# A change to a kernel

A Trainium2 kernel in raw Bass. Each change is traced through the code before it is run; then its result is given, and at the end why.

## The inputs

From the reference program:

~~~python
D_MODEL = 1024
BATCH = 1
SEQ = 512
DEPTH = 1
CHUNK = 64
EPS = 1e-6
RWKV_HEAD = 64
RWKV_HEADS = 8
RWKV_WIDTH = RWKV_HEADS * RWKV_HEAD
DECAY_LORA = 64
ICLR_LORA = 64
GATE_LORA = 128
GN_EPS = 64e-5
MLSTM_HEADS = 4
MLSTM_DK = 64
MLSTM_DV = 128
MLSTM_QK = MLSTM_HEADS * MLSTM_DK
MLSTM_WIDTH = MLSTM_HEADS * MLSTM_DV
CONV_WIDTH = 4
GATE_SOFTCAP = 15.0
MIX_WIDTH = RWKV_WIDTH + MLSTM_WIDTH
RWKV_COLS = 3 * RWKV_WIDTH + DECAY_LORA + ICLR_LORA + GATE_LORA
MLSTM_COLS = 2 * MLSTM_QK + 2 * MLSTM_WIDTH + 2 * MLSTM_HEADS
IN_COLS = RWKV_COLS + MLSTM_COLS
N_GROUPS = 4
EXPERTS_PER_GROUP = 8
N_EXPERTS = N_GROUPS * EXPERTS_PER_GROUP
TOP_K = 2
D_EXPERT = 256
D_CONV = D_MODEL
CONV_WIDTH_2 = 31
SSM_EXPAND = 2
D_INNER = SSM_EXPAND * D_MODEL
HEAD_DIM = 64
N_SSM_HEADS = D_INNER // HEAD_DIM
D_STATE = 128
SSM_CONV_WIDTH = 4
D_XBC = D_INNER + 2 * N_GROUPS * D_STATE
D_FF = ((8 * D_MODEL // 3 + 255) // 256) * 256
NORM_EPS = 1e-6
LN_EPS = 1e-5
def setup_inputs(seed=0):
    out = dict(first_inputs(seed))
    for name, value in second_inputs(seed + 1).items():
        if name != "x":
            out[name + "_2"] = value
    return out
def setup_inputs(seed=0):
    import zlib
    import numpy as np
    out = dict(_drawn_inputs(seed))
    spreads = {}
    factors = {'ada_b': 4.462,
     'mix_norm_w': 7.935,
     'rwkv_w_up': 22.04,
     'rwkv_k_k': 200.0,
     'rwkv_k_a': 4.494,
     'rwkv_gn_w': 64.0,
     'rwkv_gn_b': 200.0,
     'mlstm_conv_b': 200.0,
     'mlstm_i_b': 64.0,
     'mlstm_hn_w': 64.0,
     'ffn_norm_w': 31.816,
     'moe_b_group': 64.0,
     'moe_b_router': 64.0,
     'b_ada_mix_2': 5.571,
     'conv_dw_b_2': 8.0,
     'conv_ln_w_2': 3.976,
     'conv_ln_b_2': 35.732,
     'ssm_conv_b_2': 8.0,
     'd_skip_2': 8.0,
     'ssm_norm_w_2': 3.068,
     'b_ada_ffn_2': 4.781,
     'rwkv_w0': 8.0,
     'mlstm_conv_w': 8.0,
     'mlstm_f_b': 8.0}
    for name, (base, spread) in spreads.items():
        noise = np.random.default_rng([zlib.crc32(name.encode()), seed]).standard_normal(out[name].shape)
        drawn = base * np.exp(spread * noise) if base else spread * noise
        out[name] = __import__('jax').numpy.asarray(drawn.astype(out[name].dtype))
    for name, factor in factors.items():
        out[name] = (out[name] * factor).astype(out[name].dtype)
    return out
~~~

## The kernel

This version passes the check below. Parts that the changes do not touch are left out, as marked.

~~~python
from contextlib import ExitStack
import numpy as np
import concourse.bass as bass
from concourse import mybir
ALU = mybir.AluOpType
ACT = mybir.ActivationFunctionType
F32 = mybir.dt.float32
F32R = mybir.dt.float32r
AX = mybir.AxisListType
P = 128
T = 512
D = 1024
KD = D // P
TT = T // P
RING = 6
MORE = 18
UNIT = 8 * P
PAD = 4
TP = T + PAD
RW = 4
R_TILES = 14
M_TILES = 12
C64 = 64
DECAY = float(np.exp(-0.5))
MH = 4
CAP = 15.0
NE = 32
PAIRS = NE // 2
PAIR_UNITS = 12
MOE_FIRST = 34
MOE_UNITS = PAIRS * PAIR_UNITS
CAP_E = 64
NG = 4
EG = 8
F_TILES = 22
TAPS = 31
# ... lines 37 to 48 left out
COL, NCOL = {}, 0
for _name, _n in COLUMNS:
    COL[_name] = NCOL
# ... lines 52 to 63 left out
SMA, NSMA = {}, 0
# ... lines 65 to 67 left out
MODS = 96
MOD_EARLY = 16
MOD_ARENA = 32
# ... lines 71 to 76 stand in the diff
    "moe_w0": ("v_turned", 4),
    "dt_done": ("moe_w0", 256),
    "moe_w1": ("gate_cols_done", 1),
# ... lines 80 to 110 left out
    "seg_exp": ("m_std", 4),
    "exp_acs": ("r_lora", 2),
    "group_square": ("rate", 4),
    "group_mean": ("r_a", 4),
# ... lines 115 to 120 stand in the diff
    "y_last": ("m_proj", 12),
    "bonus_b": ("r_proj", 14),
    "c_3_landed": ("columns_landed", 16),
    "mod_landed_out": ("consts_landed", 16),
# ... lines 125 to 181 left out
    "h_tok": ("gn_std", 4),
    "logits": ("w_t", 4),
    "group_arg": ("bv", 8),
# ... lines 185 to 190 stand in the diff
    "ffn_hi": ("ssm_hi", 16),
    "ffn_lo": ("ssm_lo", 16),
    "x_kept": ("h_stored0", 32),
# ... lines 194 to 212 left out
class Steps:
    def __init__(self, engine, semaphore):
        self.engine, self.semaphore, self.count = engine, semaphore, 0
    def mark(self, instruction):
        instruction.then_inc(self.semaphore, 1)
        self.count += 1
    def wait(self):
        self.engine.wait_ge(self.semaphore, self.count)
def two_block_program(nc, x_d, w_d, mod_w_d, c_d, col_d, con_d, sma_d, lora_d, combine_d, h_d, y_d, table_d, x_kept_d, out_d):
    with ExitStack() as ctx:
        signals = {}
        def S(name):
            while name in GOES_ON:
                name = GOES_ON[name][0]
            if name not in signals:
                signals[name] = ctx.enter_context(nc.semaphore(name))
            return signals[name]
        def at_count(name, n):
            semaphore = S(name)
            while name in GOES_ON:
                name, before = GOES_ON[name]
                n = n + before
            return semaphore, n
# ... lines 236 to 239 left out
        def halves(name, over, offset, *shape):
            return nc.alloc_sbuf_tensor_at(name, [P, *shape], F32R, offset=base[over] + 4 * offset)
        ring = sb("ring", [P, RING, UNIT])
        xT = sb("xT", [P, KD, T])
        hT = sb("hT", [P, KD, T])
        col = sb("col", [P, NCOL])
        con = sb("con", [P, NCON])
        sma = sb("sma", [P, NSMA])
        mod = sb("mod", [P, 96])
        late = sb("late", [P, 3, D])
        rstd = sb("rstd", [P, 2, T])
        gain = sb("gain", [P, 8])
# ... lines 252 to 256 left out
        AW = 29920
        arena = sb("arena", [P, AW])
        bank = [ctx.enter_context(nc.psum_tensor(f"bank{b}", [P, T], F32)) for b in range(8)]
        def area(offset, *shape):
            n = int(np.prod(shape))
            assert offset + n <= AW, (offset, n)
            v = arena[:, offset:offset + n]
            if len(shape) == 2:
                v = v.rearrange("p (a b) -> p a b", a=shape[0])
            if len(shape) == 3:
                v = v.rearrange("p (a b c) -> p a b c", a=shape[0], b=shape[1])
            return v
        def column(name, i=0, rows=P):
            return col[0:rows, COL[name] + i:COL[name] + i + 1]
        def constant(name, i=0, n=P, rows=P):
            return con[0:rows, CON[name] + i * n:CON[name] + i * n + n]
        def row_to_all(row, rows, lo=0):
# ... lines 274 to 278 left out
        ident, ones, head_ones = constant("ident"), constant("ones"), constant("head_ones")
# ... lines 280 to 282 left out
        silu_c = late[:, 0, :]
        LATE_SLOTS = [(0, late[:, 1, :], 128), (1, late[:, 2, :], 256), ("_a", arena[:, 0:D], 0), ("_b", arena[:, D:2 * D], 0)]
        OUT_SLOTS = [(0, late[:, 1, :], 224), (1, late[:, 2, :], 352), ("_out", arena[:, 8192:8192 + D], 0)]
        lora_up, g_up = late[:, 1, 0:512], late[:, 1, 512:D]
        router_b = sma[:, SMA["router_b"]:SMA["router_b"] + 36]
        hi_ring_1 = [halves("hi_ring_1a", "arena", 23656, UNIT), halves("hi_ring_1b", "arena", 27752, UNIT)]
        hi_ring_2 = halves("hi_ring_2", "arena", AW - 2 * UNIT, 2, UNIT)
# ... lines 290 to 297 stand in the diff
        ring_r = halves("lo_ring", "ring", 0, RING, UNIT)
        hT_r = halves("h_lo", "hT", 0, KD, T)
        mix_h_hi_r = halves("mix_h_hi", "xT", 0, KD, T)
        dt_lo_r = halves("dt_lo", "sma", SMA["dt"], 8, 32)
        dt_hi_r = ctx.enter_context(nc.sbuf_tensor("dt_hi", [P, 8, 32], F32R))
        m_proj = area(0, M_TILES, TP)
        r_proj = area(6192, R_TILES, TP)
# ... lines 305 to 315 left out
        m_small = area(29336, 64)
        mod_ring = area(19560, MOD_RING, D)
        y_mlstm = area(2064, 4, T)
        def x_in(t, lo=0, n=T):
            return r_proj[:, t, PAD + lo:PAD + lo + n]
        at = {}
# ... lines 322 to 328 left out
        def m_rows(row, lo=0, n=T):
# ... lines 330 to 578 left out
        silu_c2 = area(5152, D)
# ... lines 580 to 693 left out
            def beside(s):
                if s in (0, 2, 4, 6):
                    pairs("rp", s // 2, r_f)
                elif s >= 8:
                    i = (s - 8) // 4
                    turn(i + 1, (kk, b_in, k_f)[i], s % 4)
# ... lines 700 to 948 left out
                    dve.tensor_tensor(into[0].rearrange("p (h t) -> p h t", h=8), bank[at[(kind, q)]][:, :].rearrange("p (h t) -> p h t", h=8), m, ALU.mult).then_inc(S("pairs"), 1)
                else:
                    dve.tensor_tensor(four(into[0]), out[:, 0, :, :], m, ALU.mult)
                    dve.tensor_tensor(four(into[1]), out[:, 1, :, :], m, ALU.mult).then_inc(S("pairs"), 1)
# ... lines 953 to 1048 left out
        first, second = area(7656, TT, EG), area(7696, TT, EG)
        tiny = area(7736, 12 * TT)
        combine = area(7796, TT, NE)
# ... lines 1052 to 1256 left out
            dve.tensor_tensor(combine[:, :, :], picked[:, :, :], rank[:, :, :], ALU.add).then_inc(S("combine"), 1)
# ... lines 1258 to 1401 left out
        def dve_sparse(dve):
# ... lines 1403 to 1405 left out
            def weigh(p, par, stored):
                weight = table_w[:, 2 * p + 1:2 * p + 2] if isinstance(p, int) else table_w[:, bass.ds(p * 2 + 1, 1)]
# ... lines 1408 to 1453 left out
        SH = 8
        y_ssm = area(0, 16, T)
        conv_sig = area(8192, 2, T)
        conv_y = area(9280, KD, T)
# ... lines 1458 to 1488 left out
        DT, DTW, ACS = range(3)
        def ssm_col(which, tt, g):
            c = (which * TT + tt) * NE + SH * g
            return ssm_cols[:, c:c + SH]
        def channel(g, i):
# ... lines 1494 to 1500 stand in the diff
                    i = u // 2
                    if u % 2 == 0:
                        project(("conv_a", g, i), ("conv_y", 2 * (g * TAPS + TAPS - 1) + i + 1), h_tiles, None, None, 6 + i)
                    else:
                        project(("conv_b", g, i), ("conv_gate", 2 * g + i + 1), h_tiles, None, None)
# ... lines 1506 to 1557 left out
            def diag(g, j):
# ... lines 1559 to 1561 left out
                for tt in range(TT):
                    for o in range(2):
                        h = 2 * j + o
                        last = mm(out[64 * o:64 * o + 64, tt * P:tt * P + P], x_dt[:, tt, h * 64:h * 64 + 64], seg[(2 * n + o) % 4][:, tt * P:tt * P + P])
                        if tt == TT - 1:
# ... lines 1567 to 1580 stand in the diff
            for which, row in ((DT, row_dt), (DTW, row_dtw), (ACS, row_acs)):
                for tt in range(TT):
                    c = (which * TT + tt) * NE
                    mm(out[:, c:c + NE], row[0:NE, tt * P:tt * P + P], ident[0:NE, 0:NE])
            mm(out[:, 3 * P:4 * P], ones[0:NE, :], last_rows[0:NE, :]).then_inc(S("ssm_cols_done"), 1)
# ... lines 1586 to 1663 left out
            for n in range(KD):
                project(("g_ssm", n), ("sig", KD + n + 1), h_tiles, None, None)
                project(("ssm_out", n), ("merge_ssm", n + 1), ssm_tiles, "ssm_lo", list(range(1, 17)) if n == 0 else None)
# ... lines 1667 to 1675 stand in the diff
                    ready[0] += 1
            def after(*key):
                upper_through(at[("unit",) + key] + 1)
                act.wait_ge(*at_count("unit_done", at[("unit",) + key]))
# ... lines 1680 to 1722 left out
            def decays(g, j):
# ... lines 1724 to 1726 left out
                for o in range(2):
# ... lines 1728 to 1731 left out
                    for tt in range(TT):
                        last = act.activation(seg[m % 4][:, tt * P:tt * P + P], bank[at[("acs", m)]][:, tt * P:tt * P + P], ACT.Exp,
                                              bias=ssm_col(ACS, tt, g)[:, m % SH:m % SH + 1], scale=-1.0)
# ... lines 1735 to 1852 left out
        def dve_mix2(dve, steps, modulate, mod_bias):
# ... lines 1854 to 1874 left out
                            dve.scalar_tensor_tensor(conv_y[:, k, back:T], u[:, 0:T - back], w, conv_y[:, k, back:T], ALU.mult, ALU.add).then_inc(S("conv_y"), 1)
# ... lines 1876 to 1952 left out
            dve.tensor_copy(ident_r[:, :], ident).then_inc(S("later"), 1)
# ... lines 1954 to 1969 left out
            dve.tensor_tensor(row_dtw[0:NE, :], row_tmp[0:NE, :], row_dt[0:NE, :], ALU.mult).then_inc(S("rows"), 1)
# ... lines 1971 to 2062 left out
            dve.wait_ge(*at_count("mod", 5))
            for n in range(KD):
                dve.wait_ge(*at_count("unit_done", at[("unit", "w_out2", n)]))
                dve.scalar_tensor_tensor(xT[:, n, :], bank[at[("w_out2", n)]][:, :], mod[:, G_2 + n:G_2 + n + 1], xT[:, n, :],
                                         ALU.mult, ALU.add).then_inc(S("x_mix2"), 1)
        ffn_act = area(0, F_TILES, T)
        ffn_silu = area(11264, 2, T)
# ... lines 2070 to 2084 stand in the diff
                act.activation(ffn_hi_r[:, n, :], ffn_act[:, n, :], ACT.Copy).then_inc(S("ffn_hi"), 1)
            for n in range(F_TILES):
                act.wait_ge(*at_count("unit_done", at[("unit", "ffn_gate", n)]))
                if n >= 2:
                    act.wait_ge(*at_count("ffn_act", n - 1))
                act.activation(ffn_silu[:, n % 2, :], bank[at[("ffn_gate", n)]][:, :], ACT.Silu).then_inc(S("ffn_silu"), 1)
# ... lines 2091 to 2093 left out
        def dve_ffn2(dve, steps):
            def lower(n):
                dve.wait_ge(*at_count("ffn_hi", n + 1))
                dve.tensor_tensor(ffn_act_r[:, n, :], ffn_act[:, n, :], ffn_hi_r[:, n, :].bitcast(F32), ALU.subtract).then_inc(S("ffn_lo"), 1)
# ... lines 2098 to 2100 left out
                dve.tensor_tensor(ffn_act[:, n, :], ffn_silu[:, n % 2, :], bank[at[("ffn_up", n)]][:, :], ALU.mult).then_inc(S("ffn_act"), 1)
# ... lines 2102 to 2104 left out
            for n in range(KD):
                dve.wait_ge(*at_count("unit_done", at[("unit", "ffn_down", n)]))
                dve.scalar_tensor_tensor(xT[:, n, :], bank[at[("ffn_down", n)]][:, :], mod[:, G_3 + n:G_3 + n + 1], xT[:, n, :],
                                         ALU.mult, ALU.add).then_inc(S("x_ffn2"), 1)
        def act_square(act, name, k):
            act.activation(hT[:, k, :], xT[:, k, :], ACT.Square).then_inc(S(name + "_square"), 1)
        def act_std(act, name):
            act.wait_ge(*at_count(name + "_sum", 1))
            act.activation(rstd[:, 0, :], bank[at[(name, "sum")]][:, :], ACT.Sqrt, bias=column("eps_norm"), scale=1 / D).then_inc(S(name + "_std"), 1)
        def act_shift(act, name, shift):
# ... lines 2115 to 2121 stand in the diff
            dve.wait_ge(*at_count(name + "_std", 1))
            steps.mark(dve.reciprocal(rstd[:, 1, :], rstd[:, 0, :]))
            steps.wait()
            for k in range(KD):
                g = gain[:, k:k + 1] if scale is not None else column(weight, k)
# ... lines 2127 to 2146 stand in the diff
            def lower(u, done):
# ... lines 2148 to 2164 stand in the diff
                hi, w = hi_unit(u), ring[:, u % RING, :]
                pool.tensor_tensor(hi, w, column("zero").broadcast_to([P, UNIT]), ALU.add).then_inc(S("split_hi"), 1)
                pool.wait_ge(*at_count("split_hi", done))
                pool.tensor_tensor(ring_r[:, u % RING, :], w, hi.bitcast(F32), ALU.subtract).then_inc(S("split"), 1)
# ... lines 2169 to 2178 stand in the diff
            pool.wait_ge(*at_count("gates_hi", 1))
            pool.tensor_tensor(gates_lo_r[:, :, :], gates_w, gates_hi_r[:, :, :].bitcast(F32), ALU.subtract).then_inc(S("gates_lo"), 1)
# ... lines 2181 to 2187 stand in the diff
            def mm(out, lhsT, rhs, start=True, stop=True):
                return pe.matmul(out, lhsT, rhs, start=start, stop=stop, skip_group_check=True)
            def flip(out, x):
                return pe.matmul(out, x, ident, start=True, stop=True, is_transpose=True, skip_group_check=True)
            rotation = [8]
            def take(key, freed_by, b=None):
                if b is None:
                    b = turn[0] % rotation[0]
                    turn[0] = (b + 1) % rotation[0]
                if freed[b] is not None:
                    pe.wait_ge(*at_count(*freed[b]))
                freed[b] = freed_by
                at[key] = b
                return bank[b]
            def project_split(key, freed_by, rhs, ready, counts, b=None):
                out = None
                n = len(rhs)
                for u in range(-(-n // 8)):
                    w_hi, w_lo = (w.rearrange("p (k n) -> p k n", k=8) for w in (
                        hi_unit(unit[0]), ring_r[:, unit[0] % RING, :]))
                    unit[0] += 1
                    pe.wait_ge(*at_count("split", unit[0] - unsplit[0]))
                    if out is None:
                        out = take(key, freed_by, b)
                    for k in range(min(8, n - 8 * u)):
                        i = 8 * u + k
                        if counts:
                            pe.wait_ge(*(at_count(ready, counts[i]) if isinstance(counts[i], int) else at_count(*counts[i])))
                        hi, lo = rhs[i]
                        mm(out[:, :], w_hi[:, k, :], hi, i == 0, False)
                        mm(out[:, :], w_lo[:, k, :], hi, False, False)
# ... lines 2219 to 2237 stand in the diff
                for k in range(KD):
                    w_hi, w_lo = (w[:, k, 4 * i:4 * i + 4] for w in (gates_hi_r, gates_lo_r))
                    hi, lo = h_tiles[k]
                    mm(out[0:MH, :], w_hi, hi, k == 0, False)
# ... lines 2242 to 2261 left out
            r_tiles(11, 12, 13)
            pe_rwkv(pe, mm, flip, take)
# ... lines 2264 to 2282 stand in the diff
                if i < MOD_ARENA:
                    slot, into = i % MOD_RING, mod_ring[:, i % MOD_RING, :]
                    if i >= MOD_RING:
                        sp.wait_ge(*at_count("mod_used", i - MOD_RING + 1))
                elif i < MOD_LATE:
                    slot, into = 1, late[:, 2, :]
                    sp.wait_ge(*at_count("mod_used", i))
                elif i < MOD_OUT:
                    slot, into, _ = LATE_SLOTS[(i - MOD_LATE) % 4]
                    sp.wait_ge(*at_count("mod_used", max(MOD_LATE, i - 3)))
                else:
# ... lines 2294 to 2329 stand in the diff
            for i in range(MOD_ARENA + 5, MOD_LATE):
                load_mod(i)
# ... lines 2332 to 2335 left out
            sp.dma_start(silu_c2, c_d[1:2, :].broadcast_to([P, D])).then_inc(S("c_2_landed"), 16)
            sp.dma_start(x_flat, x_d).then_inc(S("x_landed"), 16)
# ... lines 2338 to 2393 left out
            with sp.Fori(out_units // RING + 9, rounds) as i:
                for u in range(RING):
                    sp.wait_ge(*at_count("unit_done", (i - 1) * RING + u + 1))
                    sp.dma_start(ring[:, u, :], w_d[i * RING + u]).then_inc(S(f"landed{u}"), 16)
            for u in range(total % RING):
                sp.wait_ge(*at_count("unit_done", (rounds - 1) * RING + u + 1))
                sp.dma_start(ring[:, u, :], w_d[rounds * RING + u]).then_inc(S(f"landed{u}"), 16)
            for k in range(KD):
                sp.wait_ge(*at_count("norm_out2_h", k + 1))
                sp.dma_start(out_d[:, k * T:k * T + T], hT[:, k, :]).then_inc(S("stored"), 16)
            sp.wait_ge(*at_count("stored", 16 * KD))
        @block.scalar
        def _(act):
# ... lines 2407 to 2424 stand in the diff
            act.wait_ge(*at_count("pads", 2))
            def r_tile(t):
                if M_TILES + t + 2 < in_units:
                    act_upper(act, M_TILES + t + 2)
                act.wait_ge(*at_count("unit_done", at[("unit", "r", t)]))
                act.activation(x_in(t), bank[at[("r", t)]][:, :], ACT.Copy).then_inc(S("r_proj"), 1)
# ... lines 2431 to 2453 left out
            act_shift(act, "norm_ffn", SH_F)
            act_moe(act, steps)
            for k in range(KD):
# ... lines 2457 to 2462 stand in the diff
                act_square(act, "norm_mix2", k)
            act_std(act, "norm_mix2")
# ... lines 2465 to 2473 left out
            for k in range(KD):
                act.wait_ge(*at_count("x_ffn2", k + 1))
                act_square(act, "norm_out2", k)
            act_std(act, "norm_out2")
# ... lines 2478 to 2486 stand in the diff
                        slot, landed, w = i % MOD_RING, 16 * (i // MOD_RING + 1), mod_ring[:, i % MOD_RING, :]
                    elif i < MOD_LATE:
                        slot, landed, w = 1, 16 * (MOD_ARENA // MOD_RING + i - MOD_ARENA + 1), late[:, 2, :]
                    elif i < MOD_OUT:
                        slot, w, before = LATE_SLOTS[(i - MOD_LATE) % 4]
                        landed = before + 16 * ((i - MOD_LATE) // 4 + 1)
                    else:
                        slot, w, before = OUT_SLOTS[(i - MOD_OUT) % 3]
                        landed = before + 16 * ((i - MOD_OUT) // 3 + 1)
# ... lines 2496 to 2513 stand in the diff
            dve_q_head(dve)
            dve_gate_cols(dve)
# ... lines 2516 to 2532 left out
            for t in range(11, R_TILES):
                dve_shift(dve, t)
                if t < 13:
                    modulate(27 + t, 28 + t)
            mod_bias(MOD_ARENA, MOD_LATE)
            dve_rwkv(dve, steps)
            dve.wait_ge(*at_count("mod", 2))
            dve.wait_ge(*at_count("x_landed", 32))
            for n in range(KD):
                dve.wait_ge(*at_count("unit_done", at[("unit", "w_out", n)]))
                dve.scalar_tensor_tensor(xT[:, n, :], bank[at[("w_out", n)]][:, :], mod[:, G_M + n:G_M + n + 1], xT[:, n, :],
                                         ALU.mult, ALU.add).then_inc(S("x_mix"), 1)
                modulate(MOD_LATE + 3 * n, MOD_LATE + 3 * n + 3)
            mod_bias(MOD_LATE, MOD_OUT)
            dve.wait_ge(*at_count("mod", 4))
            dve_norm(dve, steps, "norm_ffn", "ffn_norm_w", SC_F)
            dve_moe(dve, steps)
# ... lines 2550 to 2570 stand in the diff
            pool_moe(pool)
            pool.wait_ge(*at_count("smalls_landed", 32))
            pool.tensor_tensor(dt_hi_r[:, :, :], dt_w, column("zero").rearrange("p (a b) -> p a b", a=1).broadcast_to([P, KD, 32]), ALU.add).then_inc(S("dt_hi"), 1)
# ... lines 2574 to 2580 stand in the diff
    kt = k // P
    units = -(-kt // 8)
# ... lines 2583 to 2669 left out
    rows = lambda w: w.reshape(KD, P, -1).transpose(1, 0, 2).reshape(P, -1)
# ... lines 2671 to 2695 left out
    combine = nc.dram_tensor("combine_dram", (NE, T), F32, kind="Internal").ap()
# ... lines 2697 to 2704 left out
~~~

## The check

Each version is built for the chip and then run in the instruction-level simulator with its race detector on. The run must end, and the outputs must be finite and agree with the reference within bounds. A version can fail by a data race, a semaphore race, a deadlock, NaN or inf, wrong values, a read of memory that it has not written, or a refusal by the build. The simulator fills memory that was never written with NaN and refuses most reads of bytes that still belong to an earlier tile.

## Change 1, to the kernel above

~~~diff
--- before.py
+++ after.py
@@ -71,6 +71,7 @@
 MOD_LATE = 40
 MOD_OUT = 64
 MOD_RING = 4
+FIRST = 6
 SH_M, SC_M, G_M, SH_F, SC_F, G_F = (8 * i for i in range(6))
 SH_2, SC_2, G_2, SH_3, SC_3, G_3 = (48 + 8 * i for i in range(6))
 GOES_ON = {
@@ -115,6 +116,7 @@
     "group_gain": ("m_state", 3),
     "ln_log": ("smalls_landed", 32),
     "later": ("x_landed", 32),
+    "c_2_landed": ("x_landed_b", 16),
     "mod_landed_a": ("pads", 2),
     "mod_landed_b": ("gates_done", 2),
     "gn_scaled": ("gate_bias", 2),
@@ -185,6 +187,8 @@
     "second_arg": ("u", 8),
     "assigned": ("sa", 16),
     "totals": ("r_state_sum", 7),
+    "combine": ("split_first", 6),
+    "table_clear": ("ones", 1),
     "moe_up": ("y_raw", 8),
     "sparse_act": ("gn_centred", 4),
     "norm_ffn2_hi": ("norm_mix2_hi", 8),
@@ -290,8 +294,25 @@
         SPLIT_1 = M_TILES + R_TILES + KD
         IN_UNITS = 14 * NG
         MIX_UNITS = IN_UNITS + 2 * KD
+        MIX_FIRST = MOE_FIRST + MOE_UNITS
+        FFN_FIRST = MIX_FIRST + MIX_UNITS + 4 * KD
+        hi_start_2 = halves("hi_start_2", "arena", 22616, 2, UNIT)
+        hi_late = halves("hi_late", "late", D, UNIT)
+        hi_ffn = [hi_late[:, :], hi_ring_2[:, FFN_FIRST % 2, :], hi_ring_2[:, 1 - FFN_FIRST % 2, :]]
         def hi_unit(u):
-            return hi_ring_1[u % 2][:, :] if u < SPLIT_1 else hi_ring_2[:, u % 2, :]
+            if u < SPLIT_1:
+                return hi_ring_1[u % 2][:, :]
+            if u < MIX_FIRST + 2:
+                return hi_start_2[:, u - MIX_FIRST, :]
+            if u < FFN_FIRST:
+                return hi_ring_2[:, u % 2, :]
+            return hi_ffn[(u - FFN_FIRST) % 3]
+        first_w = area(6192, FIRST, UNIT)
+        first_lo_r = halves("first_lo", "arena", 6192, FIRST, UNIT)
+        first_hi_r = halves("first_hi", "arena", 13416, FIRST, UNIT)
+        early_ones = area(6192 + FIRST * UNIT, P)
+        def mod_column(i):
+            return i if i >= MOD_EARLY else (SC_M if i % 2 == 0 else SH_M) + i // 2
         in_h_hi_r = halves("in_h_hi", "xT", 0, KD, T)
         gates_lo_r = halves("gates_lo", "sma", SMA["gates"], 8, 8)
         gates_hi_r = ctx.enter_context(nc.sbuf_tensor("gates_hi", [P, 8, 8], F32R))
@@ -1494,7 +1515,7 @@
             return 4 * g + i if i < 4 else (16 if i == 4 else 20) + g
         def n_ssm_conv(g, r, tap):
             return 24 * g + 8 * (r // 2) + 2 * tap + r % 2 + 1
-        def pe_mix2(pe, mm, flip, take, project, rotation):
+        def pe_mix2(pe, mm, flip, take, project, project_both, norm_add, rotation):
             h_tiles = [(mix_h_hi_r[:, k, :], hT_r[:, k, :]) for k in range(KD)]
             def unit_in(g, u):
                 if u < 4:
@@ -1567,14 +1588,16 @@
                             last.then_inc(S("y_diag_done"), 1)
             pe.wait_ge(*at_count("dt_lo", 1))
             out = take(("dt",), ("dt_raw", 1))
-            for k in range(KD):
-                pe.wait_ge(*at_count("norm_mix2_h", k + 1))
+            def dt_rows(k):
                 hi, lo = h_tiles[k]
                 mm(out[0:NE, :], dt_hi_r[:, k, :], hi, k == 0, False)
                 mm(out[0:NE, :], dt_lo_r[:, k, :], hi, False, False)
                 last = mm(out[0:NE, :], dt_hi_r[:, k, :], lo, False, k == KD - 1)
-            last.then_inc(S("dt_done"), 1)
-            for u in range(8):
+                if k == KD - 1:
+                    last.then_inc(S("dt_done"), 1)
+            project_both([(("conv_a", 0, 0), ("conv_y", 2 * (TAPS - 1) + 1), 6), (("conv_b", 0, 0), ("conv_gate", 1), None)],
+                         h_tiles, "norm_mix2_h", dt_rows)
+            for u in range(2, 8):
                 unit_in(0, u)
             out = take(("ssm_cols",), ("ssm_cols", 2))
             pe.wait_ge(*at_count("rows", 2))
@@ -1667,9 +1690,14 @@
             merged_tiles = [(merged_hi_r[:, k, :], merged_r[k][:, :]) for k in range(KD)]
             for n in range(KD):
                 project(("w_out2", n), ("x_mix2", n + 1), merged_tiles, "merged_lo", list(range(1, KD + 1)) if n == 0 else None)
+                if n == 0:
+                    out = take(("norm_ffn2", "sum"), ("norm_ffn2_std", 1))
+                else:
+                    norm_add("norm_ffn2", out, n - 1)
+            norm_add("norm_ffn2", out, KD - 1)
         def act_mix2(act, steps):
             first = at["first_split"]
-            ready = [first]
+            ready = [first + 4]
             def upper_through(u):
                 while ready[0] <= min(u, first + MIX_UNITS - 1):
                     act_upper(act, ready[0])
@@ -2070,15 +2098,20 @@
         ffn_act_r = halves("ffn_act_lo", "arena", 0, F_TILES, T)
         ffn_hi_r = halves("ffn_act_hi", "arena", 12288, F_TILES, T)
         ffn_h_hi_r = halves("ffn_h_hi", "arena", 23552, KD, T)
-        def pe_ffn2(pe, mm, take, project):
+        def pe_ffn2(pe, mm, take, project, project_both, norm_add):
             h_tiles = [(ffn_h_hi_r[:, k, :], hT_r[:, k, :]) for k in range(KD)]
-            for n in range(F_TILES):
-                first = list(range(1, KD + 1)) if n == 0 else None
-                project(("ffn_gate", n), ("ffn_silu", n + 1), h_tiles, "norm_ffn2_h", first)
+            project_both([(("ffn_gate", 0), ("ffn_silu", 1), None), (("ffn_up", 0), ("ffn_act", 1), None)], h_tiles, "norm_ffn2_h")
+            for n in range(1, F_TILES):
+                project(("ffn_gate", n), ("ffn_silu", n + 1), h_tiles, None, None)
                 project(("ffn_up", n), ("ffn_act", n + 1), h_tiles, None, None)
             act_tiles = [(ffn_hi_r[:, k, :], ffn_act_r[:, k, :]) for k in range(F_TILES)]
             for n in range(KD):
                 project(("ffn_down", n), ("x_ffn2", n + 1), act_tiles, "ffn_lo", list(range(1, F_TILES + 1)) if n == 0 else None)
+                if n == 0:
+                    out = take(("norm_out2", "sum"), ("norm_out2_std", 1))
+                else:
+                    norm_add("norm_out2", out, n - 1)
+            norm_add("norm_out2", out, KD - 1)
         def act_ffn2(act, steps):
             def upper(n):
                 act.wait_ge(*at_count("ffn_act", n + 1))
@@ -2115,7 +2148,7 @@
             for k in range(KD):
                 act.wait_ge(*at_count(name + "_scaled", k + 1))
                 act.activation(hT[:, k, :], hT[:, k, :], ACT.Identity, bias=mod[:, shift + k:shift + k + 1]).then_inc(S(name + "_h"), 1)
-        def dve_norm(dve, steps, name, weight, scale, in_place=False):
+        def dve_norm(dve, steps, name, weight, scale, in_place=False, between=None):
             if scale is not None:
                 steps.mark(dve.scalar_tensor_tensor(gain[:, :], mod[:, scale:scale + KD], 1.0,
                                                     col[:, COL[weight]:COL[weight] + KD], ALU.add, ALU.mult))
@@ -2127,20 +2160,27 @@
                 dst = xT if in_place else hT
                 dve.scalar_tensor_tensor(dst[:, k, :], xT[:, k, :], g, rstd[:, 1, :], ALU.mult, ALU.mult).then_inc(
                     S(name + ("_scaled" if scale is not None else "_h")), 1)
+                if between is not None and k:
+                    between(k - 1)
+            if between is not None:
+                between(KD - 1)
         def act_shift_split(act, name, shift, upper_r):
             for k in range(KD):
                 act.wait_ge(*at_count(name + "_scaled", k + 1))
                 act.activation(upper_r[:, k, :], hT[:, k, :], ACT.Identity, bias=mod[:, shift + k:shift + k + 1]).then_inc(S(name + "_hi"), 1)
-        def dve_lower(dve, name, shift, upper_r):
-            for k in range(KD):
-                dve.wait_ge(*at_count(name + "_hi", k + 1))
-                dve.scalar_tensor_tensor(hT_r[:, k, :], hT[:, k, :], mod[:, shift + k:shift + k + 1], upper_r[:, k, :].bitcast(F32),
-                                         ALU.add, ALU.subtract).then_inc(S(name + "_h"), 1)
+        def dve_lower(dve, name, shift, upper_r, k):
+            dve.wait_ge(*at_count(name + "_hi", k + 1))
+            dve.scalar_tensor_tensor(hT_r[:, k, :], hT[:, k, :], mod[:, shift + k:shift + k + 1], upper_r[:, k, :].bitcast(F32),
+                                     ALU.add, ALU.subtract).then_inc(S(name + "_h"), 1)
         def n_landed(u):
             return 16 * ((u if u < MOE_FIRST else u - MOE_UNITS) // RING + 1)
         def act_upper(act, u):
+            if u < FIRST:
+                act.wait_ge(*at_count(f"landed{u}", 16))
+                act.activation(first_hi_r[:, u, :], first_w[:, u, :], ACT.Copy).then_inc(S("split_hi"), 1)
+                return
             act.wait_ge(*at_count(f"landed{u % RING}", n_landed(u)))
-            if u >= 2:
+            if u >= MIX_FIRST + 4 or FIRST + 2 <= u < MIX_FIRST:
                 act.wait_ge(*at_count("unit_done", u - 1))
             act.activation(hi_unit(u), ring[:, u % RING, :], ACT.Copy).then_inc(S("split_hi"), 1)
         def pool_lower(pool, first, count, before):
@@ -2148,17 +2188,24 @@
                 pool.wait_ge(*at_count("split_hi", done))
                 pool.tensor_tensor(ring_r[:, u % RING, :], ring[:, u % RING, :], hi_unit(u).bitcast(F32), ALU.subtract).then_inc(S("split"), 1)
             start = 0
-            if first == 0:
-                for u in range(RING):
-                    lower(u, u + 1)
+            if first == FIRST:
+                for j in range(RING):
+                    lower(first + j, before + j + 1)
+                    if j == 2:
+                        pool.wait_ge(*at_count("unit_done", FIRST))
+                        pool.memset(r_proj[:, :, 0:PAD], 0.0).then_inc(S("pads"), 1)
                 split_gates(pool)
+                start = 1
+            if first == MIX_FIRST:
+                for j in range(RING):
+                    lower(first + j, before + j + 1)
                 start = 1
             with pool.Fori(start, count // RING) as i:
                 for j in range(RING):
-                    lower(first + j, i * RING + (before + j + 1))
+                    lower(first + start * RING + j, i * RING + (before + j + 1))
             for j in range(count // RING * RING, count):
                 lower(first + j, before + j + 1)
-        def pool_split(pool, first, count, before):
+        def pool_split(pool, first, count, before, homes=2):
             def split(u, landed, used, done):
                 pool.wait_ge(*at_count(f"landed{u % RING}", landed))
                 pool.wait_ge(*at_count("unit_done", used))
@@ -2169,10 +2216,10 @@
             with pool.Fori(0, count // RING) as i:
                 for j in range(RING):
                     u = first + j
-                    split(u, i * 16 + n_landed(u), i * RING + (u - 1), i * RING + (before + j + 1))
+                    split(u, i * 16 + n_landed(u), i * RING + (u + 1 - homes), i * RING + (before + j + 1))
             for j in range(count // RING * RING, count):
                 u = first + j
-                split(u, n_landed(u), u - 1, before + j + 1)
+                split(u, n_landed(u), u + 1 - homes, before + j + 1)
         def split_gates(pool):
             pool.wait_ge(*at_count("smalls_landed", 32))
             pool.tensor_tensor(gates_hi_r[:, :, :], gates_w, column("zero").rearrange("p (a b) -> p a b", a=1).broadcast_to([P, KD, 8]), ALU.add).then_inc(S("gates_hi"), 1)
@@ -2181,7 +2228,7 @@
         block = ctx.enter_context(nc.Block())
         @block.tensor
         def _(pe):
-            unsplit = [0]
+            unsplit = [FIRST]
             unit = [0]
             turn = [0]
             freed = [None] * 8
@@ -2219,19 +2266,61 @@
                         last = mm(out[:, :], w_hi[:, k, :], lo, False, i == n - 1)
                     last.then_inc(S("unit_done"), 1)
                 at[("unit",) + key] = unit[0]
-            def norm_sum(name, freed_by):
+            def project_both(keys, rhs, ready, beside=None):
+                outs, pairs = [], []
+                for key, freed_by, b in keys:
+                    pairs.append([w.rearrange("p (k n) -> p k n", k=8) for w in (hi_unit(unit[0]), ring_r[:, unit[0] % RING, :])])
+                    unit[0] += 1
+                    at[("unit",) + key] = unit[0]
+                pe.wait_ge(*at_count("split", unit[0] - unsplit[0]))
+                for key, freed_by, b in keys:
+                    outs.append(take(key, freed_by, b))
+                for k in range(KD):
+                    pe.wait_ge(*at_count(ready, k + 1))
+                    if beside is not None:
+                        beside(k)
+                    hi, lo = rhs[k]
+                    for out, (w_hi, w_lo) in zip(outs, pairs):
+                        mm(out[:, :], w_hi[:, k, :], hi, k == 0, False)
+                        mm(out[:, :], w_lo[:, k, :], hi, False, False)
+                        last = mm(out[:, :], w_hi[:, k, :], lo, False, k == KD - 1)
+                        if k == KD - 1:
+                            last.then_inc(S("unit_done"), 1)
+            def norm_add(name, out, k, by=ones):
+                pe.wait_ge(*at_count(name + "_square", k + 1))
+                last = mm(out[:, :], by, hT[:, k, :], k == 0, k == KD - 1)
+                if k == KD - 1:
+                    last.then_inc(S(name + "_sum"), 1)
+            def norm_sum(name, freed_by, by=ones):
                 out = take((name, "sum"), freed_by)
                 for k in range(KD):
-                    pe.wait_ge(*at_count(name + "_square", k + 1))
-                    last = mm(out[:, :], ones, hT[:, k, :], k == 0, k == KD - 1)
-                last.then_inc(S(name + "_sum"), 1)
+                    norm_add(name, out, k, by)
+            def first_units():
+                outs = [take(("m", u), ("m_proj", u + 1)) for u in range(FIRST)]
+                for k in range(KD):
+                    hi, lo = h_tiles[k]
+                    w = slice(k * P, k * P + P)
+                    pe.wait_ge(*at_count("norm_mix_hi", k + 1))
+                    for u in range(FIRST):
+                        if k == 0:
+                            pe.wait_ge(*at_count("split_first", u + 1))
+                        mm(outs[u][:, :], first_hi_r[:, u, w], hi, k == 0, False)
+                        mm(outs[u][:, :], first_lo_r[:, u, w], hi, False, False)
+                    pe.wait_ge(*at_count("norm_mix_h", k + 1))
+                    for u in range(FIRST):
+                        last = mm(outs[u][:, :], first_hi_r[:, u, w], lo, False, k == KD - 1)
+                        if k == KD - 1:
+                            last.then_inc(S("unit_done"), 1)
+                for u in range(FIRST):
+                    unit[0] += 1
+                    at[("unit", "m", u)] = unit[0]
+            pe.wait_ge(*at_count("ones", 1))
+            norm_sum("norm_mix", ("norm_mix_std", 1), early_ones)
+            h_tiles = [(in_h_hi_r[:, k, :], hT_r[:, k, :]) for k in range(KD)]
+            first_units()
+            for t in range(FIRST, M_TILES):
+                project_split(("m", t), ("m_proj", t + 1), h_tiles, None, None)
             pe.wait_ge(*at_count("consts_landed", 16))
-            norm_sum("norm_mix", ("norm_mix_std", 1))
-            h_tiles = [(in_h_hi_r[:, k, :], hT_r[:, k, :]) for k in range(KD)]
-            def h_counts(first):
-                return list(range(1, KD + 1)) if first else None
-            for t in range(M_TILES):
-                project_split(("m", t), ("m_proj", t + 1), h_tiles, "norm_mix_h", h_counts(t == 0))
             pe.wait_ge(*at_count("gates_lo", 1))
             for i in range(2):
                 out = take(("gate", i), ("gate_raw", i + 1))
@@ -2264,19 +2353,20 @@
             y_tiles = [(y_hi_r[:, RW + n, :], y_mlstm_r[:, n, :]) for n in range(MH)] + [(y_hi_r[:, n, :], y_rwkv_r[:, n, :]) for n in range(RW)]
             for n in range(KD):
                 project_split(("w_out", n), ("x_mix", n + 1), y_tiles, "y_lo", [1, 2, 3, 4, ("y_last", 2), 7, 7, 7] if n == 0 else None)
-            norm_sum("norm_ffn", ("norm_ffn_std", 1))
+                if n == 0:
+                    out = take(("norm_ffn", "sum"), ("norm_ffn_std", 1))
+                else:
+                    norm_add("norm_ffn", out, n - 1)
+            norm_add("norm_ffn", out, KD - 1)
             pe_moe(pe, mm, flip, take, unit, freed)
             norm_sum("norm_out", ("norm_out_std", 1))
             norm_sum("norm_mix2", ("norm_mix2_std", 1))
             at["first_split"] = unit[0]
-            unsplit[0] = unit[0] - SPLIT_1
+            unsplit[0] = unit[0] - (SPLIT_1 - FIRST)
             rotation[0] = 6
-            pe_mix2(pe, mm, flip, take, project_split, rotation)
+            pe_mix2(pe, mm, flip, take, project_split, project_both, norm_add, rotation)
+            pe_ffn2(pe, mm, take, project_split, project_both, norm_add)
             at["splits"] = unit[0] - at["first_split"]
-            norm_sum("norm_ffn2", ("norm_ffn2_std", 1))
-            pe_ffn2(pe, mm, take, project_split)
-            at["splits"] = unit[0] - at["first_split"]
-            norm_sum("norm_out2", ("norm_out2_std", 1))
         @block.sync
         def _(sp):
             def load_mod(i):
@@ -2294,36 +2384,38 @@
                     slot, into, _ = OUT_SLOTS[(i - MOD_OUT) % 3]
                     if i >= MOD_OUT + 3:
                         sp.wait_ge(*at_count("mod_used", i - 2))
-                sp.dma_start(into, mod_w_d[i]).then_inc(S(f"mod_landed{slot}"), 16)
+                sp.dma_start(into, mod_w_d[mod_column(i)]).then_inc(S(f"mod_landed{slot}"), 16)
             def load_unit(u):
-                if u >= RING:
+                if u >= 2 * RING:
                     sp.wait_ge(*at_count("unit_done", u - RING + 1))
-                sp.dma_start(ring[:, u % RING, :], w_d[u]).then_inc(S(f"landed{u % RING}"), 16)
+                into = first_w[:, u, :] if u < FIRST else ring[:, u % RING, :]
+                sp.dma_start(into, w_d[u]).then_inc(S(f"landed{u % RING}"), 16)
             x_flat = xT[:, :, :].rearrange("p a b -> p (a b)")
             sp.dma_start(silu_c, c_d[0:1, :].broadcast_to([P, D])).then_inc(S("c_landed"), 16)
-            for i in range(MOD_RING):
+            for i, name in enumerate(("x_landed", "x_landed_b")):
+                sp.dma_start(x_flat[:, i * 4 * T:(i + 1) * 4 * T], x_d[:, i * 4 * T:(i + 1) * 4 * T]).then_inc(S(name), 16)
+            units = w_d.shape[0]
+            for u in range(FIRST):
+                load_unit(u)
+                if u == 2:
+                    sp.dma_start(col[:, :], col_d).then_inc(S("columns_landed"), 16)
+            for i in range(MOD_EARLY):
                 load_mod(i)
-            sp.dma_start(col[:, :], col_d).then_inc(S("columns_landed"), 16)
-            sp.dma_start(x_flat, x_d).then_inc(S("x_landed"), 16)
-            for i in range(MOD_RING, MOD_EARLY):
-                load_mod(i)
+            for u in range(FIRST, 2 * RING):
+                load_unit(u)
             sp.dma_start(con[:, :], con_d).then_inc(S("consts_landed"), 16)
-            units = w_d.shape[0]
-            for u in range(RING):
-                load_unit(u)
-                if u == 0:
-                    sp.dma_start(sma[:, :], sma_d).then_inc(S("smalls_landed"), 16)
-                    sp.dma_start(late[:, 1, :], lora_d).then_inc(S("smalls_landed"), 16)
+            sp.dma_start(sma[:, :], sma_d).then_inc(S("smalls_landed"), 16)
+            sp.dma_start(late[:, 1, :], lora_d).then_inc(S("smalls_landed"), 16)
             for i in range(MOD_EARLY, MOD_EARLY + MOD_RING):
                 load_mod(i)
-            for u in range(RING, 2 * RING):
+            in_units = M_TILES + R_TILES
+            for i in range(MOD_EARLY + MOD_RING, MOD_ARENA):
+                if i % 2 == 0:
+                    load_unit(2 * RING + (i - MOD_EARLY - MOD_RING) // 2)
+                load_mod(i)
+            for u in range(3 * RING, in_units):
                 load_unit(u)
-                for i in range(2):
-                    load_mod(MOD_EARLY + MOD_RING + 2 * (u - RING) + i)
-            in_units = M_TILES + R_TILES
-            for u in range(2 * RING, in_units):
-                load_unit(u)
-                if u == 2 * RING:
+                if u == 3 * RING:
                     load_mod(MOD_ARENA)
                 if u >= 22:
                     load_mod(MOD_ARENA + u - 21)
@@ -2407,18 +2499,23 @@
             steps = Steps(act, S("scalar_step"))
             act.wait_ge(*at_count("c_landed", 16))
             act.activation(silu_c, silu_c, ACT.Silu).then_inc(S("silu_c"), 1)
+            for k in range(KD):
+                act.wait_ge(*at_count("x_landed" if k < 4 else "x_landed_b", 16))
+                act_square(act, "norm_mix", k)
+            for u in range(4):
+                act_upper(act, u)
             act.wait_ge(*at_count("columns_landed", 16))
-            act.wait_ge(*at_count("x_landed", 16))
-            for k in range(KD):
-                act_square(act, "norm_mix", k)
             act_std(act, "norm_mix")
+            for u in range(4, FIRST):
+                act_upper(act, u)
             act_shift_split(act, "norm_mix", SH_M, in_h_hi_r)
             in_units = M_TILES + R_TILES
-            for u in range(2):
+            for u in range(FIRST, FIRST + 2):
                 act_upper(act, u)
             act.wait_ge(*at_count("pads", 1))
             for t in range(M_TILES):
-                act_upper(act, t + 2)
+                if t >= FIRST:
+                    act_upper(act, t + 2)
                 act.wait_ge(*at_count("unit_done", at[("unit", "m", t)]))
                 act.activation(m_proj[:, t, PAD:TP], bank[at[("m", t)]][:, :], ACT.Sigmoid if t >= 8 else ACT.Copy).then_inc(S("m_proj"), 1)
             act_mlstm_gates(act, steps)
@@ -2457,6 +2554,8 @@
                 act.wait_ge(*at_count("x_moe", k + 1))
                 act_square(act, "norm_out", k)
             act_std(act, "norm_out")
+            for u in range(MIX_FIRST, MIX_FIRST + 4):
+                act_upper(act, u)
             for k in range(KD):
                 act.wait_ge(*at_count("norm_out_h", k + 1))
                 act.dma_start(x_kept_d[:, k * T:k * T + T], xT[:, k, :]).then_inc(S("x_kept"), 16)
@@ -2478,9 +2577,6 @@
         @block.vector
         def _(dve):
             steps = Steps(dve, S("vector_step"))
-            dve.wait_ge(*at_count("columns_landed", 16))
-            for i, name in enumerate(("mlstm_i_b", "mlstm_f_b")):
-                dve.tensor_scalar(m_small[0:MH, i:i + 1], column(name, rows=MH), 1 / CAP, None, ALU.mult).then_inc(S("gate_bias"), 1)
             def modulate(lo, hi):
                 for i in range(lo, hi):
                     if i < MOD_ARENA:
@@ -2496,18 +2592,40 @@
                     dve.wait_ge(*at_count(f"mod_landed{slot}", landed))
                     if i in (0, 48, MOD_OUT):
                         dve.wait_ge(*at_count("silu_c", 1 + (0, 48, MOD_OUT).index(i)))
-                    dve.scalar_tensor_tensor(w, w, 1.0, silu_c2 if 48 <= i < MOD_OUT else silu_c, ALU.mult, ALU.mult, accum_out=mod[:, i:i + 1]).then_inc(S("mod_used"), 1)
+                    dve.scalar_tensor_tensor(w, w, 1.0, silu_c2 if 48 <= i < MOD_OUT else silu_c, ALU.mult, ALU.mult, accum_out=mod[:, mod_column(i):mod_column(i) + 1]).then_inc(S("mod_used"), 1)
             def mod_bias(lo, hi):
                 dve.wait_ge(*at_count("mod_used", hi))
                 dve.tensor_tensor(mod[:, lo:hi], mod[:, lo:hi], col[:, COL["ada_b"] + lo:COL["ada_b"] + hi], ALU.add).then_inc(S("mod"), 1)
-            modulate(0, MOD_EARLY)
-            mod_bias(0, MOD_EARLY)
-            dve.wait_ge(*at_count("mod", 1))
-            dve_norm(dve, steps, "norm_mix", "mix_norm_w", SC_M)
-            dve_lower(dve, "norm_mix", SH_M, in_h_hi_r)
+            def early_gain(k):
+                dve.wait_ge(*at_count("mod_used", 2 * k + 2))
+                both = slice(SH_M + k, SC_M + k + 1, SC_M - SH_M)
+                bias = slice(COL["ada_b"] + SH_M + k, COL["ada_b"] + SC_M + k + 1, SC_M - SH_M)
+                steps.mark(dve.tensor_tensor(mod[:, both], mod[:, both], col[:, bias], ALU.add))
+                steps.wait()
+                steps.mark(dve.scalar_tensor_tensor(gain[:, k:k + 1], mod[:, SC_M + k:SC_M + k + 1], 1.0, column("mix_norm_w", k), ALU.add, ALU.mult))
+            for u in range(FIRST):
+                dve.wait_ge(*at_count("split_hi", u + 1))
+                dve.tensor_tensor(first_lo_r[:, u, :], first_w[:, u, :], first_hi_r[:, u, :].bitcast(F32), ALU.subtract).then_inc(S("split_first"), 1)
+            dve.wait_ge(*at_count("norm_mix_std", 1))
+            steps.mark(dve.reciprocal(rstd[:, 1, :], rstd[:, 0, :]))
+            dve.wait_ge(*at_count("columns_landed", 16))
+            modulate(0, 2)
+            early_gain(0)
+            for k in range(KD):
+                steps.wait()
+                dve.scalar_tensor_tensor(hT[:, k, :], xT[:, k, :], gain[:, k:k + 1], rstd[:, 1, :], ALU.mult, ALU.mult).then_inc(S("norm_mix_scaled"), 1)
+                if k < KD - 1:
+                    modulate(2 * k + 2, 2 * k + 4)
+                dve_lower(dve, "norm_mix", SH_M, in_h_hi_r, k)
+                if k < KD - 1:
+                    early_gain(k + 1)
+            dve.engine_nop().then_inc(S("mod"), 1)
+            for i, name in enumerate(("mlstm_i_b", "mlstm_f_b")):
+                dve.tensor_scalar(m_small[0:MH, i:i + 1], column(name, rows=MH), 1 / CAP, None, ALU.mult).then_inc(S("gate_bias"), 1)
             modulate(MOD_EARLY, MOD_ARENA)
             mod_bias(MOD_EARLY, MOD_ARENA)
             dve_q_k(dve)
+            dve.wait_ge(*at_count("consts_landed", 16))
             dve_gate_rows(dve, steps)
             for t in range(3):
                 dve_shift(dve, t)
@@ -2550,21 +2668,18 @@
             dve.wait_ge(*at_count("x_moe", KD))
             dve_norm(dve, steps, "norm_out", "final_norm_w", None, in_place=True)
             dve.wait_ge(*at_count("norm_out_h", KD))
-            dve_norm(dve, steps, "norm_mix2", "norm_mix_w_2", SC_2)
-            dve_lower(dve, "norm_mix2", SH_2, mix_h_hi_r)
+            dve_norm(dve, steps, "norm_mix2", "norm_mix_w_2", SC_2, between=lambda k: dve_lower(dve, "norm_mix2", SH_2, mix_h_hi_r, k))
             dve_mix2(dve, steps, modulate, mod_bias)
             dve.wait_ge(*at_count("x_mix2", KD))
-            dve_norm(dve, steps, "norm_ffn2", "norm_ffn_w_2", SC_3)
-            dve_lower(dve, "norm_ffn2", SH_3, ffn_h_hi_r)
+            dve_norm(dve, steps, "norm_ffn2", "norm_ffn_w_2", SC_3, between=lambda k: dve_lower(dve, "norm_ffn2", SH_3, ffn_h_hi_r, k))
             dve_ffn2(dve, steps)
             dve.wait_ge(*at_count("x_ffn2", KD))
             dve_norm(dve, steps, "norm_out2", "final_norm_w_2", None)
         @block.gpsimd
         def _(pool):
             pool.memset(m_proj[:, :, 0:PAD], 0.0).then_inc(S("pads"), 1)
-            pool.memset(r_proj[:, :, 0:PAD], 0.0).then_inc(S("pads"), 1)
-            pool.wait_ge(*at_count("columns_landed", 16))
-            pool_lower(pool, 0, M_TILES + R_TILES, 0)
+            pool.memset(early_ones, 1.0).then_inc(S("ones"), 1)
+            pool_lower(pool, FIRST, M_TILES + R_TILES - FIRST, FIRST)
             pool_rwkv(pool, Steps(pool, S("pool_step")))
             pool.wait_ge(*at_count("y_in_done", 2 * TT))
             pool_split(pool, M_TILES + R_TILES, KD, M_TILES + R_TILES)
@@ -2574,7 +2689,9 @@
             pool.wait_ge(*at_count("dt_hi", 1))
             pool.tensor_tensor(dt_lo_r[:, :, :], dt_w, dt_hi_r[:, :, :].bitcast(F32), ALU.subtract).then_inc(S("dt_lo"), 1)
             pool_lower(pool, at["first_split"], MIX_UNITS, SPLIT_1)
-            pool_split(pool, at["first_split"] + MIX_UNITS, at["splits"] - MIX_UNITS, SPLIT_1 + MIX_UNITS)
+            pool_split(pool, MIX_FIRST + MIX_UNITS, 4 * KD, SPLIT_1 + MIX_UNITS)
+            pool.wait_ge(*at_count("mod_used", MODS))
+            pool_split(pool, FFN_FIRST, at["splits"] - (FFN_FIRST - MIX_FIRST), SPLIT_1 + FFN_FIRST - MIX_FIRST, 3)
 def _units(w, columns=None):
     w = w if columns is None else w[:, columns]
     k, n = w.shape
~~~

### Trace

1. Hunks in order.
- Constants: `FIRST = 6`; `GOES_ON` chains `c_2_landed` on `x_landed_b`, `combine` on `split_first`, `table_clear` on `ones`.
- Homes: `hi_start_2`, `hi_late`, `hi_ffn`, `first_w`, `first_lo_r`, `first_hi_r`, `early_ones`, `mod_column`.
- `pe_mix2` and `pe_ffn2`: `project_both` runs two units k by k; `norm_add` is interleaved with `w_out2` and `ffn_down`. `ready` starts at `first + 4`.
- `dve_norm` gains `between`; `dve_lower` takes one k.
- `act_upper`, `pool_lower`, `pool_split`: new waits, peeled rounds, `homes`.
- PE start: `first_units`, with `unsplit = [FIRST]`. `w_out` interleaves `norm_ffn`.
- SP: x in halves, units 0–5 to the arena, mods reordered.
- ACT: early squares and splits; units 226–229 split after `norm_out`.
- DVE: early gain per k; `gate_bias` later; a consts wait.
- Pool: r pads later, `early_ones`, columns wait dropped.

2. Arena at the start, in floats. `first_w` is 6192..12336, `early_ones` 12336..12464, `first_hi` 13416..19560, `mod_ring` 19560..23656, `hi_ring_1` from 23656. `m_proj` ends at 12·516 = 6192 and `r_proj` covers 6192..13416. The r pads lie inside `first_w`, so the moved memset matters: it stands after `pool.wait_ge(*at_count("unit_done", FIRST))`, when all six first units have been read. `r_tile` writes come after `pads` 2 and unit 13.

3. Does anything write 13416..19560 while PE still reads `first_hi_r`? While PE reads it, ACT writes in the arena only `m_proj` and `hi_ring_1` until its gates, both outside that range. DVE's `dve_q_k` has left-out targets, but DVE first runs `modulate(MOD_EARLY, MOD_ARENA)`. `load_mod(20)` is issued after `load_unit(12)`, which waits `unit_done` 7. DVE's wait for that mod therefore comes after unit 6, and all six first units are complete.

4. Units 0 and 6 both raise `landed0` by 16. Can both be in flight, so that `act_upper(0)`'s wait for 16 is met by a mixture? The Trainium skill's DMA page warns that two DMAs in flight on one semaphore do exactly that. Between them SP issues `load_mod(0..15)`; number 4 waits `mod_used` 1 and number 15 waits 12. DVE's first modulate follows `dve.wait_ge(*at_count("split_hi", u + 1))` for u to 5, and ACT raises `split_hi` only after each landed wait. Unit 6 is thus issued after all six waits were met. `n_landed(6)` = 32 agrees.

5. Start-up deadlock? ACT squares need the x halves. `norm_sum` needs `ones` from Pool and the squares. `act_std` needs `col`, issued after unit 2. ACT splits 4 and 5 follow std, which does not depend on DVE. DVE then gets `split_hi` 6 and `norm_mix_std`. SP's `load_mod(4)` needs `mod_used` 1, whose inputs (mod 0, `silu_c`) are earlier. No cycle.

6. Early gain, k=0: `modulate(0, 2)` fills columns 8 and 0; the wait is `mod_used` 2. The slice 0:9:8 names columns 0 and 8, and the bias slice matches. `steps` marks reciprocal 1, add 2, gain 3; the add is waited before the gain, and the loop waits 3 before scaling. For k=7 the columns are 7 and 15 and the wait is 16. ACT's bias column is ordered through `norm_mix_scaled`. `in_h_hi` overwrites `xT[:,k]` only after the scaled instruction read it.

7. Split counts. ACT raises `split_hi` for units 0–5 but `split` starts at unit 6. PE waits `unit[0] - 6`: unit 6 waits 1. `pool_lower(pool, FIRST, 20, 6)` peels done 7..12; the loop runs i=1,2 with units 12+j, giving 13..24; the tail is units 24, 25 with done 25, 26. At w_out `before` is 26. At mix2 `unsplit` = 226−28 = 198, so unit 226 waits split 29, and 28 had gone before. Agreed.

8. Can Pool's wait after j=2 block? Lowering unit 8 needs ACT at t=6, after m tiles 0–5, which already imply `unit_done` 6. `act_upper(8)` waits `unit_done` 7, the last read of home 0 by unit 6. It closes. The loop of mods 20..31 needs units 6–11 only (`load_unit(17)` waits 12), which depend on ACT, PE and Pool, not on later DVE work.

9. Does Pool read `column("zero")` unlanded in `split_gates`? It stands after `split_hi` 12, and ACT had waited `columns_landed` before unit 6. DVE has its own wait before column use, and a consts wait before `dve_gate_rows`. PE waits consts before the gates, and its norm used `early_ones`. Ordered.

10. First-unit banks: norm on 0, m0..m5 on 1..6, m6 on 7, m7 on 0 after `norm_mix_std`, m8 on 1 after `m_proj` 1. Six open accumulation groups lie in six banks, so no `first_mm` clears another's bits, as the Trainium skill's PSUM page requires.

11. Held norm bank. With rotation 8, w_out 0 takes b, norm b+1, n=1..6 take b+2..b+7, n=7 takes b after `x_mix` 1. Norm's bank is not retaken. In mix2 `rotation[0] = 6` is set first: then `w_out2` n=6 would want norm's bank, waiting `norm_ffn2_std`, which needs squares 7 and 8 and so outputs 6 and 7. That would be a deadlock. Does rotation return to 8 before `w_out2`? `rotation` is passed as a mutable list to `pe_mix2`, an argument needed only to change it; the changing line is left out. The printed lines do not show the failure.

12. Mix homes: MIX_FIRST = 34+192 = 226, FFN_FIRST = 226+72+32 = 330. Units 226, 227 use `hi_start_2` 22616..24664; 228, 229 use `hi_ring_2`. Unit 230 waits `unit_done` 229, after 228. Pool's peeled six cover the odd homes. ACT makes these four after all of `x_moe`. Which mix2 buffers share 22616..24664 is left out.

13. FFN homes: 330 late slot 1, 331 ring 0 (last 328), 332 ring 1 (last 329). With `homes` 3 the wait is u−2: 331 waits 329. The late slot is guarded by `mod_used` 96; `dve_ffn2` takes no modulate, so those mods are finished before it. A period of 3 divides 6, so the loop's fixed homes hold. `ffn_h_hi` ends at 27648, below 27872. `project_both` needs two splits at once and three homes exist.

14. `project_both` in mix2: conv_a key, bank 6 and count 61 equal what `unit_in(0, 0)` gave; `range(2, 8)` skips exactly those two. `dt_rows` reads `out` before it is reassigned. `between(k-1)` lowers after scaling k and waits `_hi` k; ACT needs only scaled k. Squares over `hT` start after the projections that read it.

15. Forecast: a pass. The riskiest new access is the reuse of `landed0..5` and of the r_proj area by the first six units. It closes with DVE's `split_hi` wait before any `mod_used` and with Pool's `unit_done` 6 before the pads. What remains open is the left-out rotation reset (deadlock) and the buffers beside `hi_start_2` (race).

Verdict before the run: it passes the check (chance of passing: 77 in 100).

### Result

The version passed the check. It also gave the right result on a Trainium2 chip.

## Why change 1 passed

A near version failed with a semaphore race:

~~~text
SemaphoreRace: Activation (I-10517) waits for semaphore $198 x_landed >= 16, which can be met by SP (I-9731) (incremented it to 16) and also by SP (I-9734) (incremented it to 64): on hardware the wait may pass after either.
~~~

From that version to this one:

~~~diff
--- before.py
+++ after.py
@@ -116,5 +116,6 @@
     "group_gain": ("m_state", 3),
     "ln_log": ("smalls_landed", 32),
-    "later": ("x_landed", 80),
+    "later": ("x_landed", 32),
+    "c_2_landed": ("x_landed_b", 16),
     "mod_landed_a": ("pads", 2),
     "mod_landed_b": ("gates_done", 2),
@@ -2202,5 +2203,5 @@
             with pool.Fori(start, count // RING) as i:
                 for j in range(RING):
-                    lower(first + j, i * RING + (before + j + 1))
+                    lower(first + start * RING + j, i * RING + (before + j + 1))
             for j in range(count // RING * RING, count):
                 lower(first + j, before + j + 1)
@@ -2392,6 +2393,6 @@
             x_flat = xT[:, :, :].rearrange("p a b -> p (a b)")
             sp.dma_start(silu_c, c_d[0:1, :].broadcast_to([P, D])).then_inc(S("c_landed"), 16)
-            for i in range(4):
-                sp.dma_start(x_flat[:, i * 2 * T:(i + 1) * 2 * T], x_d[:, i * 2 * T:(i + 1) * 2 * T]).then_inc(S("x_landed"), 16)
+            for i, name in enumerate(("x_landed", "x_landed_b")):
+                sp.dma_start(x_flat[:, i * 4 * T:(i + 1) * 4 * T], x_d[:, i * 4 * T:(i + 1) * 4 * T]).then_inc(S(name), 16)
             units = w_d.shape[0]
             for u in range(FIRST):
@@ -2500,5 +2501,5 @@
             act.activation(silu_c, silu_c, ACT.Silu).then_inc(S("silu_c"), 1)
             for k in range(KD):
-                act.wait_ge(*at_count("x_landed", 16 * (k // 2 + 1)))
+                act.wait_ge(*at_count("x_landed" if k < 4 else "x_landed_b", 16))
                 act_square(act, "norm_mix", k)
             for u in range(4):
@@ -2655,5 +2656,5 @@
             dve_rwkv(dve, steps)
             dve.wait_ge(*at_count("mod", 2))
-            dve.wait_ge(*at_count("x_landed", 80))
+            dve.wait_ge(*at_count("x_landed", 32))
             for n in range(KD):
                 dve.wait_ge(*at_count("unit_done", at[("unit", "w_out", n)]))
~~~

The easiest place to break is the early load of x. Two DMAs are issued with no wait between them, and ACT starts squaring the first half while the second may be in flight. Each half has its own semaphore through `for i, name in enumerate(("x_landed", "x_landed_b")):`, and ACT waits for 16 on the matching one.

The near version issued four DMAs, all raising `x_landed` by 16, and ACT waited `16 * (k // 2 + 1)`. The message says that `x_landed >= 16` can be met by I-9731 and also by I-9734; those counts are the ones to which the first and the fourth of those loads raise it. The `pool_lower` line also differs between the versions, but it touches no load of x and the message does not concern it. The DMA page of the Trainium skill gives the rule: engines finish independently, so increments of a later DMA in flight can fill an earlier one's count. Squares could then read part of x before it landed.

The later reuses stay apart. The x reload raises `x_landed` to 32, and `c_2_landed` goes on from 16 on `x_landed_b`. Both follow SP's `mod_used` waits for mods 37 to 39. DVE raises those only after `norm_mix_std`, hence after ACT's squares and both waits for 16.

The trace in hindsight. The forecast was right, but the trace never tested the x semaphores. Step 4 applied the deciding rule, only to `landed0`; step 5 merely says "ACT squares need the x halves". Step 15 therefore names another riskiest access.

Step 7 is false in "unit 226 waits split 29": `project_both` counts both units before its single wait, so it waits 228 − 198 = 30.

Step 2 is false in "The r pads lie inside `first_w`". At 516 floats a tile, the pads of tiles 0 to 11 do, but tile 12's, at 12384, lie in `early_ones` and tile 13's, at 12900, in neither. The wait for `unit_done` 6 still covers them, since PE reads `early_ones` before the first units.

Steps 11 and 12 rested on left-out lines. The pass settles that the bank rotation does not deadlock and that the simulator finds no race on `hi_start_2`; the chip run gave right values.

To carry over. When a load is split into several DMAs so that compute can start on the first part, check that each part waited for separately has its own semaphore while they are in flight together, and that later increments of that semaphore follow the earlier wait or the increments which that wait counted.
